# A change to a kernel

A Trainium2 kernel in raw Bass. Each change is traced through the code before it is run; then its result is given, and at the end why.

## The inputs

From the reference program:

~~~python
D_MODEL = 2048
BATCH = 1
SEQ = 256
DEPTH = 2
CHUNK = 64
EPS = 1e-6
A_BLOCK = 128
A_GROUPS = 4
A_WIDTH = D_MODEL // 2
A_GROUP_DIM = A_WIDTH // A_GROUPS
B_WINDOWS = (2, 4, 8, 16)
B_GROUPS = len(B_WINDOWS)
B_WIDTH = D_MODEL // 2
B_GROUP_DIM = B_WIDTH // B_GROUPS
EVEN_IN = 2 * A_WIDTH + B_WIDTH
EVEN_MIX = A_WIDTH + B_WIDTH
C_HEADS = 16
C_HEAD_DIM = 128
C_WIDTH = C_HEADS * C_HEAD_DIM
Q_BLOCK = 128
ODD_IN = 3 * C_WIDTH + C_HEADS
D_FF = 5632
CONV_WIDTH = 3
N_EVEN = (DEPTH + 1) // 2
N_ODD = DEPTH // 2
kernel_name = 'hybrid_gmlp_pool_fox_encoder'
_drawn_inputs = setup_inputs
def setup_inputs(seed: int = 0) -> dict:
    key = jax.random.key(seed)
    ks = jax.random.split(key, 20)
    f32 = jnp.float32
    def nrm(k, shape, scale):
        return jax.random.normal(k, shape, f32) * scale
    return {
        'x': nrm(ks[0], (BATCH, SEQ, D_MODEL), 1.0),
        'norm_mix_g': 1.0 + nrm(ks[1], (DEPTH, D_MODEL), 0.05),
        'norm_ffn_g': 1.0 + nrm(ks[2], (DEPTH, D_MODEL), 0.05),
        'final_norm_g': 1.0 + nrm(ks[3], (D_MODEL,), 0.05),
        'w_in_even': nrm(ks[4], (N_EVEN, D_MODEL, EVEN_IN), D_MODEL ** -0.5),
        'ln_v_g': 1.0 + nrm(ks[5], (N_EVEN, A_GROUPS, A_GROUP_DIM), 0.05),
        'ln_v_b': nrm(ks[6], (N_EVEN, A_GROUPS, A_GROUP_DIM), 0.02),
        'w_spatial': nrm(ks[7], (N_EVEN, A_GROUPS, A_BLOCK, A_BLOCK), A_BLOCK ** -0.5),
        'b_spatial': 1.0 + nrm(ks[8], (N_EVEN, A_GROUPS, A_BLOCK), 0.1),
        'w_pool': nrm(ks[9], (N_EVEN, B_GROUPS, B_GROUP_DIM, B_GROUP_DIM), B_GROUP_DIM ** -0.5),
        'pool_scale': 1.0 + nrm(ks[10], (N_EVEN, B_WIDTH), 0.1),
        'w_out_even': nrm(ks[11], (N_EVEN, EVEN_MIX, D_MODEL), EVEN_MIX ** -0.5),
        'w_in_odd': nrm(ks[12], (N_ODD, D_MODEL, ODD_IN), D_MODEL ** -0.5),
        'b_forget': jax.random.uniform(ks[13], (N_ODD, C_HEADS), f32, 1.0, 5.0),
        'w_out_odd': nrm(ks[14], (N_ODD, C_WIDTH, D_MODEL), C_WIDTH ** -0.5),
        'w_up': nrm(ks[15], (DEPTH, D_MODEL, 2 * D_FF), D_MODEL ** -0.5),
        'conv_w': nrm(ks[16], (DEPTH, CONV_WIDTH, 2 * D_FF), CONV_WIDTH ** -0.5),
        'conv_b': nrm(ks[17], (DEPTH, 2 * D_FF), 0.02),
        'w_down': nrm(ks[18], (DEPTH, D_FF, D_MODEL), D_FF ** -0.5),
    }
def setup_inputs(seed=0):
    import zlib
    import numpy as np
    out = dict(_drawn_inputs(seed))
    spreads = {}
    factors = {'ln_v_g': 3.074, 'ln_v_b': 7.312, 'conv_b': 3.409}
    for name, (base, spread) in spreads.items():
        noise = np.random.default_rng([zlib.crc32(name.encode()), seed]).standard_normal(out[name].shape)
        drawn = base * np.exp(spread * noise) if base else spread * noise
        out[name] = __import__('jax').numpy.asarray(drawn.astype(out[name].dtype))
    for name, factor in factors.items():
        out[name] = (out[name] * factor).astype(out[name].dtype)
    return out
~~~

## The kernel

This version passes the check below. Parts that the changes do not touch are left out, as marked.

~~~python
from contextlib import ExitStack
import concourse.bass as bass
from concourse import mybir
ALU = mybir.AluOpType
ACT = mybir.ActivationFunctionType
F32 = mybir.dt.float32
F32R = mybir.dt.float32r
AX_X = mybir.AxisListType.X
P = 128
RING = 4
LEAD = 3
PIECE = 2048
KC = 16
TOK = 256
# ... lines 15 to 20 left out
def build(nc, x_in, norm_mix_g, norm_ffn_g, final_norm_g, w_in_even, ln_v_g, ln_v_b, w_spatial,
          b_spatial, w_pool, pool_scale, w_out_even, w_in_odd, b_forget, w_out_odd, w_up, conv_w,
          conv_b, w_down, out, c_dram):
    D = x_in.shape[2]
    FF = w_down.shape[1]
    HEADS = b_forget.shape[1]
    FT = FF // P
    GROUP = 4
    NG = FT // GROUP
    AW = D // 2
    AG = ln_v_g.shape[1]
    GD = AW // AG
# ... lines 33 to 40 stand in the diff
    N_OUT1 = N_MIX1 + 48
    N_END = N_FFN[1] + 12 * NG
    OUT0_ORDER = [(c, q) for c in range(4) for q in (2, 3, 0, 1)]
    OUT1_ORDER = [(0, 0), (0, 1), (0, 2), (1, 0), (1, 1), (1, 2), (0, 3), (1, 3)] + \
                 [(c, q) for c in (2, 3) for q in range(4)]
    Q_POOL, Q_U, Q_WPOOL = 0, [4, 9, 10, 11], 5
    Q_FFN = [12, 12 + 4 * NG + 16]
# ... lines 48 to 55 left out
    W_IN0, W_OUT0, W_IN1, W_OUT1 = (by_rows(w[0]) for w in (w_in_even, w_out_even, w_in_odd, w_out_odd))
    W_UP = [by_rows(w_up[l]) for l in range(2)]
    W_DOWN = [by_rows(w_down[l]) for l in range(2)]
    W_POOL = w_pool[0].rearrange("g (k p) n -> p (g k) n", p=P)
    X_IN = x_in[0].rearrange("(t p) d -> p t d", p=P)
    OUT = out[0].rearrange("(t p) d -> p t d", p=P)
    with ExitStack() as ctx:
        def sb(name, shape, dt=F32):
            return ctx.enter_context(nc.sbuf_tensor(name, shape, dt))
        def sem(name):
            return ctx.enter_context(nc.semaphore(name))
        psT = ctx.enter_context(nc.psum_tensor("ps_turned", [P, 4, 512], F32))
        psA = ctx.enter_context(nc.psum_tensor("ps_straight", [P, 4, 512], F32))
        x = sb("x", [P, 2, D])
        H = sb("h_split", [P, KC, 2 * TOK], F32R)
        Y = sb("y_split", [P, KC, 2 * TOK], F32R)
        raw = sb("w_raw", [P, RING, PIECE])
        wh = sb("w_high", [P, RING, PIECE], F32R)
        wl = sb("w_low", [P, RING, PIECE], F32R)
        wf_split = sb("wf_split", [P, 2, KC * HEADS], F32R)
        cols = sb("feature_columns", [P, 88])
        taps = sb("conv_columns", [P, 2, 4, 2 * FT])
        ident = sb("ident", [P, P])
        ones = sb("ones", [P, P])
        rstdT = sb("rstd_rows", [P, TOK])
        diag = sb("diag", [P, 2, P])
        small = sb("small", [P, 160])
        causal = sb("causal", [P, P])
        work = sb("work", [P, 5760])
# ... lines 85 to 87 left out
        vsum, vmu, vsq, vvar, vsd, vrr, vnt = (small[:, 24 + 8 * i:32 + 8 * i] for i in range(7))
        rmax, nmax, rsum, rinv = (small[:, 80 + 2 * i:82 + 2 * i] for i in range(4))
        cq = small[:, 88:120].rearrange("p (t h) -> p t h", t=2)
# ... lines 91 to 98 stand in the diff
        pp, pa, pb = (work[:, 4096 + 544 * i:4640 + 544 * i].rearrange("p (m t) -> p m t", m=2) for i in range(3))
        w_sp = work[:, 4640:5152].rearrange("p (g s) -> p g s", g=AG)
        ub = work[:, 4640:5152].rearrange("p (m t) -> p m t", m=2)
        gt = work[:, 5184:5696].rearrange("p (m t) -> p m t", m=2)
# ... lines 103 to 109 left out
        bf = work[:, 3456:3472]
# ... lines 111 to 113 left out
        wf_raw = work[:, 4864:5120]
# ... lines 115 to 118 left out
        s_raw = [sem(f"raw_landed{i}") for i in range(RING)]
        s_x = [sem(f"x_landed{i}") for i in range(4)]
        s_rows = sem("rows_landed")
        s_conv = sem("conv_rows_landed")
        s_sp = sem("spatial_landed")
        s_bs = sem("spatial_bias_landed")
        s_wf = sem("forget_weights_landed")
        s_fg = sem("final_gain_landed")
        s_high = sem("high_ready")
        s_low = sem("low_ready")
        s_used = sem("piece_used")
        s_const = sem("constants_ready")
        s_vec = sem("vectors_turned")
        s_cols = sem("columns_ready")
        s_spT = sem("spatial_turned")
        s_WT = sem("spatial_weights_ready")
        s_wsum = sem("spatial_sums_done")
        s_wsr = sem("spatial_sums_read")
        s_wp = sem("pool_product_done")
        s_turn = sem("x_turned")
        s_turn_hi = sem("turned_high")
        s_turned = sem("h_ready")
# ... lines 141 to 143 left out
        s_diag = sem("diag_ready")
        s_bc = sem("rstd_spread")
        s_rstd = sem("rstd_ready")
        s_spare = sem("low_half_copied")
        s_added = sem("panel_added")
        s_xadd = sem("x_added")
        s_z = sem("z_ready")
# ... lines 151 to 157 left out
        s_plo = sem("pooled_low")
# ... lines 159 to 165 left out
        s_yalo = sem("ya_low")
# ... lines 167 to 172 left out
        s_actlo = sem("act_low")
        s_wfs = sem("forget_weights_split")
# ... lines 175 to 197 left out
        s_vc = sem("vector_chain")
        s_ac = sem("scalar_chain")
        def quad(w, q, c):
# ... lines 201 to 206 stand in the diff
            def load(c, src, r=0):
                if not (isinstance(r, int) and c < RING):
                    sp.wait_ge(s_low, at(c - RING + 1, 12, r))
# ... lines 210 to 228 stand in the diff
                B = N_FFN[l]
                def panels(c, g, pair, r=0):
                    for j, first in enumerate((0, FF)):
                        for k in range(2):
                            col = value(sp, at(512 * g + 256 * pair + first, 512, r))
                            load(c + 2 * j + k, W_UP[l][:, 8 * k:8 * k + 8, bass.ds(col, 256)], r)
                def down(c, g, r=0):
# ... lines 236 to 242 stand in the diff
                    down(B + 12, 0, r)
                    panels(B + 16, 1, 1, r)
                panels(B + 116, NG - 1, 0)
                panels(B + 120, NG - 1, 1)
# ... lines 247 to 264 left out
            for n in range(4):
                sp.wait_ge(s_fin, n + 1)
                sp.dma_start(OUT[:, :, 512 * n:512 * n + 512], x[:, :, 512 * n:512 * n + 512]).then_inc(s_out, 16)
            sp.wait_ge(s_out, 64)
        @block.gpsimd
        def _(pool):
            pool.memset(ident[:, :], 0.0).then_inc(s_const, 1)
# ... lines 272 to 274 left out
            pool.memset(ones[:, :], 1.0).then_inc(s_const, 1)
# ... lines 276 to 308 left out
        def _(a):
            def fenced(ins, s, count):
                ins.then_inc(s, 1)
                a.wait_ge(s, count)
            chain = [0]
            def link(ins):
                chain[0] += 1
                fenced(ins, s_ac, chain[0])
            def high(c, r=0):
                s = c % RING
                if isinstance(r, int) and c >= N_END:
                    return
                a.wait_ge(s_raw[s], at(16 * (c // RING + 1), 16 * 12 // RING, r))
                if not (isinstance(r, int) and c < RING):
                    a.wait_ge(s_used, at(c - RING + 1, 12, r))
                a.activation(wh[:, s, :], raw[:, s, :], ACT.Copy).then_inc(s_high, 1)
            def copy_low_half(q, slot, c, r=0, bank=None):
                if c is not None:
                    a.wait_ge(s_used, at(c + 1, 12, r))
                if not (isinstance(r, int) and q == 0):
                    a.wait_ge(s_added, at(q, 4, r))
                src = psT[:, 2 * slot:2 * slot + 2, TOK:] if bank is None else psA[:, bank:bank + 2, TOK:]
                fenced(a.activation(spare, src, ACT.Copy), s_spare, at(q + 1, 4, r))
            def squares(s, n):
                if s == 0:
                    a.wait_ge(s_x[n], 16)
                else:
                    a.wait_ge(s_xadd, X_READY[s] + n + 1)
                    if n == 0:
                        a.wait_ge(s_added, Q_READY[s])
                for t in range(2):
                    ins = a.activation(spare.rearrange("p m t -> p (m t)"), x[:, t, 512 * n:512 * n + 512], ACT.Square,
                                       accum_out=ssq[:, t, n:n + 1])
                    if t == 0:
                        link(ins)
                fenced(ins, s_sq, 4 * s + n + 1)
            def turned_high(s, n):
# ... lines 346 to 352 stand in the diff
            def root(s):
                a.wait_ge(s_ms, s + 1)
                fenced(a.activation(sd, ms, ACT.Sqrt), s_sd, s + 1)
            a.dma_start(rows[0:32, :], norm_mix_g.rearrange("l (m p) -> (l m) p", p=P)).then_inc(s_rows, 16)
            a.dma_start(rows[32:64, :], norm_ffn_g.rearrange("l (m p) -> (l m) p", p=P)).then_inc(s_rows, 16)
            a.dma_start(rows[64:72, :], pool_scale[0].rearrange("(m p) -> m p", p=P)).then_inc(s_rows, 16)
            a.dma_start(rows[72:80, :], ln_v_g[0].rearrange("g (m p) -> (g m) p", p=P)).then_inc(s_rows, 16)
            a.dma_start(rows[80:88, :], ln_v_b[0].rearrange("g (m p) -> (g m) p", p=P)).then_inc(s_rows, 16)
            for l in range(2):
                a.dma_start(conv_rows[:, l, 0:3, :], conv_w[l].rearrange("j (m p) -> m j p", p=P)).then_inc(s_conv, 16)
# ... lines 363 to 381 stand in the diff
                        ins = a.activation(z[:, t, 512 * c + GD * g:512 * c + GD * g + GD],
                                           psA[:, 2 * c + t, GD * g:GD * g + GD], ACT.Gelu,
                                           scale=rstd[:, t:t + 1], accum_out=vsum[:, i:i + 1])
                fenced(ins, s_z, c + 1)
# ... lines 386 to 397 left out
            def yb_high(j):
                a.wait_ge(s_added, Q_WPOOL + j + 1)
# ... lines 400 to 406 left out
            def ya_high(j):
                a.wait_ge(s_ya, j + 1)
                if j == 0:
                    a.wait_ge(s_used, N_WPOOL + 1)
                fenced(a.activation(Y[:, 2 * j:2 * j + 2, 0:TOK], ub, ACT.Copy), s_yahi, j + 1)
            for n in range(N_OUT0 + 16):
                k = n - N_OUT0
# ... lines 414 to 419 stand in the diff
                    z_squares(n - 8)
# ... lines 421 to 446 stand in the diff
                if k >= 4 and k % 4 == 0:
                    squares(1, k // 4 - 1)
            def scale_last_tap(l, j, g, r=0):
                q = 44 * l + 4 * g + j
                a.wait_ge(s_up, at(q + 1, 4, r))
                if j % 2 == 0 and q >= 2:
                    a.wait_ge(s_act, at(q // 2, 2, r))
                for m in range(2):
                    i = at(2 * (j // 2) + m + 4 * g + FT * (j % 2), 4, r)
                    ins = a.activation(cc[j % 2][:, m, :], up[:, m, 2:], ACT.Identity,
                                       scale=taps[:, l, 2, bass.ds(i, 1)], bias=taps[:, l, 3, bass.ds(i, 1)])
                fenced(ins, s_tap, at(q + 1, 4, r))
            def silu(l, pair, g, r=0):
                q = 44 * l + 4 * g + 2 * pair
                a.wait_ge(s_conved, at(q + 1, 4, r))
                fenced(a.activation(cc[0], cc[0], ACT.Silu), s_silu, at(q // 2 + 1, 2, r))
            def act_high(l, pair, g, free, r=0, to=0):
                i = 22 * l + 2 * g + pair
                a.wait_ge(s_act, at(i + 1, 2, r))
                a.wait_ge(s_used, at(free + 1, 12, r))
                y = 4 * to + 2 * pair
                fenced(a.activation(Y[:, y:y + 2, 0:TOK], act, ACT.Copy), s_acthi, at(i + 1, 2, r))
            def ffn(l):
                B, Q, s = N_FFN[l], Q_FFN[l], 1 + 2 * l
                for k in range(8):
                    if k == 0:
# ... lines 473 to 487 stand in the diff
                        if k == 0:
                            scale_last_tap(l, 3, 0, r)
# ... lines 490 to 500 left out
                        if k in (1, 3, 9, 11):
                            j = {1: 0, 3: 1, 9: 2, 11: 3}[k]
                            copy_low_half(Q + 4 + j, j % 2, c + k, r)
                c, g = B + 116, NG - 1
                for k in range(16):
                    if k == 0:
# ... lines 507 to 512 stand in the diff
                        silu(l, k // 4, g)
                    if k == 5:
# ... lines 515 to 522 left out
                    if k == 10 and l == 1:
                        a.wait_ge(s_actlo, 4 * NG)
                        a.dma_start(final_g, final_norm_g.unsqueeze(0).to_broadcast([P, D])).then_inc(s_fg, 16)
# ... lines 526 to 535 stand in the diff
                fenced(a.activation(probs[:, P:3 * P], probs[:, P:3 * P], ACT.Exp, bias=nmax[:, 1:2],
                                    accum_out=rsum[:, 1:2]), s_exp, at(hh + 1, 4, r))
            def head_probsT(hh, bank, r=0):
# ... lines 539 to 546 left out
            def heads_of_group(first, r=0):
                c = N_MIX1 + 12 * first
                for k in range(12):
                    hh = 4 * first
                    if first == 0 and k == 0:
                        turned_high(2, 2)
# ... lines 553 to 560 stand in the diff
                        fenced(a.activation(fe, fe, ACT.Ln, bias=1.0), s_fe, 1)
                    if first and k in (0, 2, 4):
                        head_probsT(hh - 3 + k // 2, psA[:, 3, :], r)
# ... lines 564 to 570 left out
                    if k == 5:
                        a.wait_ge(s_used, at(c + 4, 12, r))
                        if first == 0:
                            a.wait_ge(s_rstd, 3)
# ... lines 575 to 610 left out
        def _(ve):
            def fenced(ins, s, count):
                ins.then_inc(s, 1)
                ve.wait_ge(s, count)
            chain = {"n": 0, "r": 0, "step": 0}
            def link(ins):
                chain["n"] += 1
                fenced(ins, s_vc, at(chain["n"], chain["step"], chain["r"]))
            def low(c, r=0):
                if isinstance(r, int) and c >= N_END:
                    return
                s = c % RING
                ve.wait_ge(s_high, at(c + 1, 12, r))
                if not (isinstance(r, int) and c < RING):
                    ve.wait_ge(s_used, at(c - RING + 1, 12, r))
                ve.tensor_tensor(wl[:, s, :], raw[:, s, :], wh[:, s, :].bitcast(F32), ALU.subtract).then_inc(s_low, 1)
# ... lines 627 to 636 left out
            def turned_low(s, n):
                for kk in range(4):
                    k = 4 * n + kk
# ... lines 640 to 646 stand in the diff
            def add_to_x(i, n, c, r=0):
                ve.wait_ge(s_used, at(c + 1, 12, r))
# ... lines 649 to 652 left out
            def mean_square(s):
                ve.wait_ge(s_sq, 4 * s + 4)
                link(ve.tensor_reduce(ms, ssq, AX_X, ALU.add))
                fenced(ve.tensor_scalar(ms, ms, 1.0 / D, EPS, ALU.mult, ALU.add), s_ms, s + 1)
# ... lines 657 to 662 left out
            def spread_rstd(s):
                ve.wait_ge(s_sd, s + 1)
                refined_rsqrt(rstd, ms, sd, rr, nt)
                for t in range(2):
                    ins = ve.tensor_scalar(diag[:, t, :], ident[:, :], rstd[:, t:t + 1], None, ALU.mult)
# ... lines 668 to 694 stand in the diff
                add_halves(pp[:, :, 16:], Q_POOL + j, j % 2)
                link(per_token(pp[:, :, 16:], rstdT[:, :]))
                src, bufs = pp, [pb, pa] if j % 2 else [pa, pb]
                if j > 0:
                    ve.wait_ge(s_phi, j)
                for i in range(j + 1):
                    sh, dst = 1 << i, bufs[i % 2]
                    lo = 2 * sh if i < j else 16
# ... lines 703 to 737 left out
            for n in range(N_OUT0 + 16):
                k = n - N_OUT0
# ... lines 740 to 745 stand in the diff
                if n == 9:
                    ve.wait_ge(s_zsq, 2)
                    fenced(ve.tensor_scalar(vvar, vsq, 1.0 / GD, EPS, ALU.mult, ALU.add), s_var, 1)
                if n == 11:
                    ve.wait_ge(s_zsd, 1)
                    refined_rsqrt(vrr, vvar, vsd, vrr, vnt)
                    for t in range(2):
                        for g in range(AG):
# ... lines 754 to 771 stand in the diff
                    split_low(0, ub, s_yahi, 1, s_yalo)
# ... lines 773 to 780 stand in the diff
                if k >= 0 and k % 4 == 3:
                    add_to_x(A_OUT0 + k // 4, k // 4, n)
            def take_up(l, j, g, r=0):
                q = Q_FFN[l] + 4 * g + j
                add_halves(up[:, :, 2:], q, j % 2, r)
                fenced(per_token(up[:, :, 2:], rstdT[:, :]), s_up, at(44 * l + 4 * g + j + 1, 4, r))
            def conv(l, j, g, r=0):
                q, c = 44 * l + 4 * g + j, cc[j % 2]
                ve.wait_ge(s_tap, at(q + 1, 4, r))
                for back in (1, 2):
                    for m in range(2):
                        i = at(2 * (j // 2) + m + 4 * g + FT * (j % 2), 4, r)
                        ins = ve.scalar_tensor_tensor(
                            out=c[:, m, :], in0=up[:, m, 2 - back:TOK + 2 - back],
                            scalar=taps[:, l, 2 - back, bass.ds(i, 1)], in1=c[:, m, :], op0=ALU.mult, op1=ALU.add)
                        if back == 1 and m == 1:
                            link(ins)
                fenced(ins, s_conved, at(q + 1, 4, r))
# ... lines 799 to 807 left out
            def ffn(l):
                B, s = N_FFN[l], 1 + 2 * l
                for k in range(8):
                    if k == 0:
                        turned_low(s, 3)
# ... lines 813 to 820 stand in the diff
                        act_low(l, 0, 0)
# ... lines 822 to 829 stand in the diff
                    for k in range(12):
                        if k == 0:
                            conv(l, 3, 0, r)
# ... lines 833 to 851 left out
                for k in range(16):
# ... lines 853 to 856 left out
                        act_low(l, 1, g - 1)
                    if k in (2, 4, 6, 8):
# ... lines 859 to 864 stand in the diff
                        act_low(l, 1, g, to=1)
                    if k >= 14 and l == 0:
# ... lines 867 to 904 left out
            def heads_of_group(first, r=0):
                c, hh = N_MIX1 + 12 * first, 4 * first
                for k in range(12):
                    if first == 0 and k == 0:
# ... lines 909 to 917 stand in the diff
                    if first and k in (1, 3):
                        head_logits(hh - 2 + k // 2, psA[:, 2, :], r)
# ... lines 920 to 981 left out
        def _(pe):
            def turned_half(c, k, slot, acts, r=0):
                s = c % RING
                hi = wh[:, s, :].rearrange("p (k n) -> p k n", k=8)
                lo = wl[:, s, :].rearrange("p (k n) -> p k n", k=8)
                pe.wait_ge(s_low, at(c + 1, 12, r))
                for m in range(2):
                    bank = psT[:, 2 * slot + m, :]
                    for kk in range(8):
                        K = 8 * k + kk
                        pe.matmul(bank, hi[:, kk, P * m:P * m + P], acts[:, K, :], start=(K == 0), stop=False,
                                  skip_group_check=True)
                        ins = pe.matmul(bank[:, TOK:], lo[:, kk, P * m:P * m + P], acts[:, K, 0:TOK], start=False,
                                        stop=(K == KC - 1), skip_group_check=True)
                ins.then_inc(s_used, 1)
            def straight_quad(c, slot, acts, k0, first, last, r=0):
                s = c % RING
                hi = wh[:, s, :].rearrange("p (k n) -> p k n", k=4)
                lo = wl[:, s, :].rearrange("p (k n) -> p k n", k=4)
                pe.wait_ge(s_low, at(c + 1, 12, r))
                for t in range(2):
                    bank = psA[:, 2 * slot + t, :]
# ... lines 1004 to 1009 left out
                ins.then_inc(s_used, 1)
            def transpose_x(s, n):
                if n < 2:
                    if s:
                        pe.wait_ge(s_added, Q_READY[s])
                        if s == 3:
                            pe.wait_ge(s_attlo, HEADS)
                else:
                    pe.wait_ge(s_turned, 4 * s + n - 1)
                if s:
                    pe.wait_ge(s_xadd, X_READY[s] + n + 1)
                else:
# ... lines 1022 to 1099 stand in the diff
                    for g in range(AG):
                        for m in range(2):
                            for b in range(2):
# ... lines 1103 to 1106 left out
            for n, (c, q) in enumerate(OUT0_ORDER):
# ... lines 1108 to 1111 left out
                if c == 0:
                    pe.wait_ge(s_yblo if q >= 2 else s_yalo, 2 * (q % 2) + 2)
# ... lines 1114 to 1116 left out
            def panel(l, g, j, c, r=0):
                q = Q_FFN[l] + 4 * g + j
                if g or j >= 2 or not isinstance(r, int):
                    pe.wait_ge(s_added, at(q - 1, 4, r))
                for k in range(2):
                    turned_half(c + k, k, j % 2, H, r)
            def down(l, g, c, r=0, frm=0, transposes=False):
                if frm:
                    pe.wait_ge(s_actlo, 22 * l + 2 * g + 2)
                else:
                    pe.wait_ge(s_actlo, at(22 * l + 2 * g + 2, 2, r))
# ... lines 1128 to 1132 left out
                        transpose_x(2, n - 1)
            def ffn(l):
                B, s = N_FFN[l], 1 + 2 * l
# ... lines 1136 to 1145 stand in the diff
                    panel(l, 1, 0, B + 8, r)
                    panel(l, 1, 1, B + 10, r)
                    down(l, 0, B + 12, r)
# ... lines 1149 to 1155 left out
            def scores(hh, bank, group, r=0):
# ... lines 1157 to 1165 left out
                pe.matmul(bank[:, P:3 * P], qT[:, m, P:TOK], kT[:, m, :], start=False, stop=True,
                          skip_group_check=True).then_inc(s_sc, 1)
# ... lines 1168 to 1174 left out
            def attend(hh, bank, group, r=0):
# ... lines 1176 to 1180 left out
                pe.matmul(bank[:, P:TOK], v[:, 1, f:f + P], probsT[:, TOK:3 * P], start=False, stop=True,
                          skip_group_check=True).then_inc(s_att, 1)
            def forget_sums():
                pe.wait_ge(s_wfs, 2)
# ... lines 1185 to 1289 left out
~~~

## The check

Each version is built for the chip and then run in the instruction-level simulator with its race detector on. The run must end, and the outputs must be finite and agree with the reference within bounds. A version can fail by a data race, a semaphore race, a deadlock, NaN or inf, wrong values, a read of memory that it has not written, or a refusal by the build. The simulator fills memory that was never written with NaN and refuses most reads of bytes that still belong to an earlier tile.

## Change 1, to the kernel above

~~~diff
--- before.py
+++ after.py
@@ -33,8 +33,8 @@
     assert (D, FF, GD, HEADS) == (2048, 5632, 256, 16) and x_in.shape[1] == TOK
     N_V0 = 0
     N_POOL = 8
-    N_U = [16, 19, 21, 23]
-    N_WPOOL = 18
+    N_U = [(16, 17), (18, 20), (21, 22), (23, 24)]
+    N_WPOOL = 19
     N_OUT0 = 25
     N_FFN = [41, 41 + 132 + 64]
     N_MIX1 = N_FFN[0] + 12 * NG
@@ -91,8 +91,8 @@
         inv_count = small[:, 120:136]
         spare = work[:, 3584:4096].rearrange("p (m t) -> p m t", m=2)
         z = work[:, 0:2048].rearrange("p (t d) -> p t d", t=2)
-        rows = work[0:88, 0:128]
-        conv_rows = work[0:2 * FT, 128:1152].rearrange("p (l j c) -> p l j c", l=2, j=4)
+        rows = work[0:88, 5184:5312]
+        conv_rows = work[0:2 * FT, 2048:3072].rearrange("p (l j c) -> p l j c", l=2, j=4)
         WT = work[:, 2048:2560].rearrange("p (g t) -> p g t", g=AG)
         WTsum = work[:, 2560:3072].rearrange("p (g t) -> p g t", g=AG)
         bs = work[:, 3072:3584].rearrange("p (g t) -> p g t", g=AG)
@@ -201,6 +201,9 @@
             return w[:, 4 * q:4 * q + 4, 512 * c:512 * c + 512]
         def half(w, k, c):
             return w[:, 8 * k:8 * k + 8, c:c + 256]
+        def turned_bank(s, n, kk):
+            ps, b = (psA, 0) if n == 3 and s in (1, 3) else (psT, 2 * (n % 2))
+            return ps[:, b + kk // 2, TOK * (kk % 2):TOK * (kk % 2) + TOK]
         block = ctx.enter_context(nc.Block())
         @block.sync
         def _(sp):
@@ -210,19 +213,20 @@
                 kk = src.shape[1]
                 sp.dma_start(raw[:, c % RING, :].rearrange("p (k n) -> p k n", k=kk), src)\
                     .then_inc(s_raw[c % RING], 16)
-            for n in range(4):
-                sp.dma_start(x[:, :, 512 * n:512 * n + 512], X_IN[:, :, 512 * n:512 * n + 512]).then_inc(s_x[n], 16)
             for c in range(2):
                 for q in range(4):
+                    if c == 0:
+                        sp.dma_start(x[:, :, 512 * q:512 * q + 512], X_IN[:, :, 512 * q:512 * q + 512])\
+                            .then_inc(s_x[q], 16)
                     load(N_V0 + 4 * c + q, quad(W_IN0, q, 2 + c))
             for j in range(4):
                 for k in range(2):
                     load(N_POOL + 2 * j + k, half(W_IN0, k, 2 * AW + 256 * j))
             for j in range(4):
                 for k in range(2):
-                    load(N_U[j] + k, half(W_IN0, k, 256 * j))
-                if j == 0:
-                    load(N_WPOOL, W_POOL)
+                    if N_U[j][k] == N_WPOOL + 1:
+                        load(N_WPOOL, W_POOL)
+                    load(N_U[j][k], half(W_IN0, k, 256 * j))
             for n, (c, q) in enumerate(OUT0_ORDER):
                 load(N_OUT0 + n, quad(W_OUT0, q, c))
             def load_ffn(l):
@@ -236,7 +240,9 @@
                     row = value(sp, at(4 * g, 4, r))
                     for n in range(4):
                         load(c + n, W_DOWN[l][:, bass.ds(row, 4), 512 * n:512 * n + 512], r)
-                panels(B, 0, 0)
+                for k in range(2):
+                    for j in range(2):
+                        load(B + 2 * k + j, half(W_UP[l], k, FF * j))
                 panels(B + 4, 0, 1)
                 with sp.Fori(0, NG - 2) as r:
                     panels(B + 8, 1, 0, r)
@@ -346,7 +352,7 @@
                 a.wait_ge(s_turn, 4 * s + n + 1)
                 for kk in range(4):
                     k = 4 * n + kk
-                    ins = a.activation(H[:, k, 0:TOK], psT[:, 2 * (n % 2) + kk // 2, TOK * (kk % 2):TOK * (kk % 2) + TOK],
+                    ins = a.activation(H[:, k, 0:TOK], turned_bank(s, n, kk),
                                        ACT.Copy, scale=cols[:, GAIN[s] + k:GAIN[s] + k + 1])
                     if kk % 2:
                         fenced(ins, s_turn_hi, 8 * s + 2 * n + kk // 2 + 1)
@@ -363,19 +369,15 @@
                 a.dma_start(conv_rows[:, l, 3, :], conv_b[l].rearrange("(m p) -> m p", p=P)).then_inc(s_conv, 16)
             a.dma_start(w_sp, w_spatial[0].rearrange("g t s -> t g s")).then_inc(s_sp, 16)
             a.dma_start(bs, b_spatial[0:1, :, :].to_broadcast([P, AG, P])).then_inc(s_bs, 16)
-            for n in range(4):
-                squares(0, n)
             a.wait_ge(s_cols, 1)
             for n in range(4):
                 turned_high(0, n)
-            for n in range(LEAD):
-                high(n)
-            root(0)
+                if n < LEAD:
+                    high(n)
             def gelu_v(c):
                 a.wait_ge(s_used, N_V0 + 4 * c + 4)
                 if c == 0:
-                    a.wait_ge(s_rstd, 1)
-                    a.wait_ge(s_cols, 3)
+                    a.wait_ge(s_diag, 1)
                 for t in range(2):
                     for g in range(2):
                         i = 4 * t + 2 * c + g
@@ -414,6 +416,11 @@
                 if k >= 0 and k % 4 == 1 and k > 4:
                     turned_high(1, k // 4 - 1)
                 high(n + LEAD)
+                if n in (0, 1):
+                    squares(0, 2 * n)
+                    squares(0, 2 * n + 1)
+                if n == 1:
+                    root(0)
                 if n in (3, 7):
                     gelu_v(n // 4)
                 if n in (8, 9):
@@ -421,26 +428,26 @@
                 if n == 10:
                     a.wait_ge(s_var, 1)
                     fenced(a.activation(vsd, vvar, ACT.Sqrt), s_zsd, 1)
-                if N_POOL <= n < N_U[0] and n % 2:
+                if N_POOL <= n < N_POOL + 8 and n % 2:
                     copy_low_half(Q_POOL + n // 2 - 4, (n // 2) % 2, n)
-                if N_POOL + 2 <= n <= N_U[0] and n % 2 == 0:
+                if N_POOL + 2 <= n <= N_POOL + 8 and n % 2 == 0:
                     pooled_high(n // 2 - 5)
-                if n == N_U[0] + 1:
+                if n == N_U[0][1]:
                     copy_low_half(Q_U[0], 0, n)
-                if n == N_WPOOL:
-                    for j in range(4):
+                if n in (N_WPOOL - 1, N_WPOOL):
+                    for j in (0, 1) if n < N_WPOOL else (2, 3):
                         if j < 3:
                             a.wait_ge(s_wp, j + 1)
                         copy_low_half(Q_WPOOL + j, 0, n if j == 3 else None, bank=2 * (j % 2))
                         yb_high(j)
-                if n == N_U[1] + 1:
+                if n == N_U[1][1]:
                     gelu_u(0)
                     ya_high(0)
                     copy_low_half(Q_U[1], 1, n)
                     gelu_u(1)
                     ya_high(1)
-                if n in (N_U[2] + 1, N_U[3] + 1):
-                    j = 2 if n == N_U[2] + 1 else 3
+                if n in (N_U[2][1], N_U[3][1]):
+                    j = 2 if n == N_U[2][1] else 3
                     copy_low_half(Q_U[j], j % 2, n)
                     gelu_u(j)
                     ya_high(j)
@@ -473,15 +480,16 @@
                         squares(s, 3)
                         turned_high(s, 3)
                         root(s)
-                    if k in (2, 4, 6):
-                        scale_last_tap(l, k // 2 - 1, 0)
-                    if k in (3, 7):
-                        silu(l, k // 4, 0)
+                    if k in (3, 4, 6):
+                        scale_last_tap(l, {3: 0, 4: 1, 6: 2}[k], 0)
+                    if k in (4, 7):
+                        silu(l, k // 7, 0)
                     if k == 5:
                         act_high(l, 0, 0, B - 1)
                     high(B + k + LEAD)
-                    if k % 2:
-                        copy_low_half(Q + k // 2, (k // 2) % 2, B + k)
+                    if k in (2, 3, 5, 7):
+                        j = {2: 0, 3: 1, 5: 2, 7: 3}[k]
+                        copy_low_half(Q + j, j % 2, B + k)
                 with a.Fori(0, NG - 2) as r:
                     c = B + 8
                     for k in range(12):
@@ -507,6 +515,14 @@
                         scale_last_tap(l, 3, g - 1)
                     if k == 1:
                         act_high(l, 1, g - 1, c - 5)
+                    if l == 0 and k == 2:
+                        a.wait_ge(s_yalo, 4)
+                        a.dma_start(wf_raw.rearrange("p (k h) -> p k h", k=KC), W_IN1[:, :, 3 * D:3 * D + HEADS])\
+                            .then_inc(s_wf, 16)
+                        a.dma_start(bf, b_forget.to_broadcast([P, HEADS])).then_inc(s_wf, 16)
+                    if l == 0 and k == 10:
+                        a.wait_ge(s_wf, 32)
+                        fenced(a.activation(wf_split[:, 0, :], wf_raw, ACT.Copy), s_wfs, 1)
                     if k in (2, 4, 6, 8):
                         scale_last_tap(l, k // 2 - 1, g)
                     if k in (3, 7):
@@ -526,10 +542,6 @@
                     if k >= 13:
                         squares(s + 1, k - 13)
             ffn(0)
-            a.wait_ge(s_added, Q_FFN[0] + 4 * NG)
-            a.wait_ge(s_actlo, 22)
-            a.dma_start(wf_raw.rearrange("p (k h) -> p k h", k=KC), W_IN1[:, :, 3 * D:3 * D + HEADS]).then_inc(s_wf, 16)
-            a.dma_start(bf, b_forget.to_broadcast([P, HEADS])).then_inc(s_wf, 16)
             def head_exp(hh, r=0):
                 a.wait_ge(s_mx, at(hh + 1, 4, r))
                 a.activation(probs[:, 0:P], probs[:, 0:P], ACT.Exp, bias=nmax[:, 0:1], accum_out=rsum[:, 0:1])
@@ -553,8 +565,6 @@
                         squares(2, 3)
                         turned_high(2, 3)
                         root(2)
-                        a.wait_ge(s_wf, 32)
-                        fenced(a.activation(wf_split[:, 0, :], wf_raw, ACT.Copy), s_wfs, 1)
                     if first == 0 and k == 2:
                         a.wait_ge(s_fl, 1)
                         link(a.activation(fe, fe, ACT.Exp))
@@ -640,7 +650,7 @@
                     if kk % 2 == 0:
                         ve.wait_ge(s_turn_hi, 8 * s + 2 * n + kk // 2 + 1)
                     ins = ve.scalar_tensor_tensor(
-                        out=H[:, k, TOK:], in0=psT[:, 2 * (n % 2) + kk // 2, TOK * (kk % 2):TOK * (kk % 2) + TOK],
+                        out=H[:, k, TOK:], in0=turned_bank(s, n, kk),
                         scalar=cols[:, GAIN[s] + k:GAIN[s] + k + 1], in1=H[:, k, 0:TOK].bitcast(F32),
                         op0=ALU.mult, op1=ALU.subtract)
                 fenced(ins, s_turned, 4 * s + n + 1)
@@ -668,27 +678,21 @@
                 fenced(ins, s_diag, s + 1)
             def take_rstd(s):
                 ve.wait_ge(s_bc, s + 1)
-                fenced(ve.tensor_copy(rstdT[:, :], psA[:, 3, 0:TOK]), s_rstd, s + 1)
+                bank = psA[:, 3, :] if s else psT[:, 1, :]
+                fenced(ve.tensor_copy(rstdT[:, :], bank[:, 0:TOK]), s_rstd, s + 1)
             ve.wait_ge(s_vec, 1)
             fenced(ve.tensor_copy(cols[:, :], psA[:, 0, 0:88]), s_cols, 1)
-            for l in range(2):
-                ve.wait_ge(s_vec, l + 2)
-                fenced(ve.tensor_copy(taps[:, l, :, :], psA[:, 1 + l, 0:4 * 2 * FT].rearrange("p (j m) -> p j m", j=4)),
-                       s_cols, l + 2)
             for n in range(4):
                 turned_low(0, n)
-            for n in range(LEAD):
-                low(n)
-            mean_square(0)
-            spread_rstd(0)
-            ve.wait_ge(s_spT, 1)
-            ve.wait_ge(s_bs, 16)
-            link(ve.tensor_copy(WT, psA[:, 3, :].rearrange("p (g t) -> p g t", g=AG)))
-            fenced(ve.memset(WT[64:P, :, 0:64], 0.0), s_WT, 1)
-            take_rstd(0)
-            ve.wait_ge(s_wsum, 1)
-            fenced(ve.tensor_copy(WTsum, psA[:, 2, :].rearrange("p (g t) -> p g t", g=AG)), s_wsr, 1)
-            link(ve.memset(pp[:, :, 0:16], 0.0))
+                if n < LEAD:
+                    low(n)
+            def spatial_weights():
+                for l in range(2):
+                    ve.wait_ge(s_vec, l + 2)
+                    link(ve.tensor_copy(taps[:, l, :, :], psT[:, 2 + l, 0:4 * 2 * FT].rearrange("p (j m) -> p j m", j=4)))
+                ve.wait_ge(s_spT, 1)
+                link(ve.tensor_copy(WT, psT[:, 0, :].rearrange("p (g t) -> p g t", g=AG)))
+                fenced(ve.memset(WT[64:P, :, 0:64], 0.0), s_WT, 1)
             ve.wait_ge(s_const, 4)
             def pool_windows(j):
                 W = 2 << j
@@ -740,6 +744,17 @@
                 if k >= 0 and k % 4 == 1 and k > 4:
                     turned_low(1, k // 4 - 1)
                 low(n + LEAD)
+                if n == 1:
+                    mean_square(0)
+                    spread_rstd(0)
+                if n == 4:
+                    spatial_weights()
+                if n == 5:
+                    take_rstd(0)
+                    ve.wait_ge(s_wsum, 1)
+                    fenced(ve.tensor_copy(WTsum, psT[:, 0, :].rearrange("p (g t) -> p g t", g=AG)), s_wsr, 1)
+                    link(ve.memset(pp[:, :, 0:16], 0.0))
+                    ve.wait_ge(s_bs, 16)
                 if n == 8:
                     ve.wait_ge(s_z, 2)
                     fenced(ve.tensor_scalar(vmu, vsum, -1.0 / GD, None, ALU.mult), s_mu, 1)
@@ -754,18 +769,18 @@
                             i, zg = 4 * t + g, z[:, t, GD * g:GD * g + GD]
                             ins = ve.tensor_scalar(zg, zg, vmu[:, i:i + 1], vrr[:, i:i + 1], ALU.add, ALU.mult)
                     fenced(ins, s_zn, 1)
-                if N_POOL <= n < N_U[0] and n % 2:
+                if N_POOL <= n < N_POOL + 8 and n % 2:
                     pool_windows(n // 2 - 4)
-                if N_POOL + 2 <= n <= N_U[0] and n % 2 == 0:
+                if N_POOL + 2 <= n <= N_POOL + 8 and n % 2 == 0:
                     j = n // 2 - 5
                     split_low(2 * j, pa[:, :, 16:], s_phi, j + 1, s_plo)
-                if n == N_U[0] + 1:
+                if n == N_U[0][1]:
                     add_halves(gt, Q_U[0], 0)
-                if n == N_WPOOL:
-                    for j in range(4):
+                if n in (N_WPOOL - 1, N_WPOOL):
+                    for j in (0, 1) if n < N_WPOOL else (2, 3):
                         add_halves(ub, Q_WPOOL + j, 0, bank=2 * (j % 2))
                         yb_low(j)
-                if n == N_U[1] + 1:
+                if n == N_U[1][1]:
                     fenced(ve.tensor_tensor(ub, gt, rstdT[:, :].unsqueeze(1).to_broadcast([P, 2, TOK]), ALU.mult),
                            s_u, 1)
                     gate(0)
@@ -773,8 +788,8 @@
                     u_ready(1)
                     gate(1)
                     split_low(2, ub, s_yahi, 2, s_yalo)
-                if n in (N_U[2] + 1, N_U[3] + 1):
-                    j = 2 if n == N_U[2] + 1 else 3
+                if n in (N_U[2][1], N_U[3][1]):
+                    j = 2 if n == N_U[2][1] else 3
                     u_ready(j)
                     gate(j)
                     split_low(2 * j, ub, s_yahi, j + 1, s_yalo)
@@ -813,8 +828,8 @@
                         link(ve.memset(up[:, :, 0:2], 0.0))
                         mean_square(s)
                         spread_rstd(s)
-                    if k in (2, 4, 6):
-                        conv(l, k // 2 - 1, 0)
+                    if k in (3, 4, 6):
+                        conv(l, {3: 0, 4: 1, 6: 2}[k], 0)
                     if k == 4:
                         product(l, 0, 0)
                     if k == 5:
@@ -822,8 +837,8 @@
                     low(B + k + LEAD)
                     if k == 1:
                         take_rstd(s)
-                    if k % 2:
-                        take_up(l, k // 2, 0)
+                    if k in (2, 3, 5, 7):
+                        take_up(l, {2: 0, 3: 1, 5: 2, 7: 3}[k], 0)
                 with ve.Fori(0, NG - 2) as r:
                     c, before = B + 8, chain["n"]
                     chain.update(r=r, step=FFN_LINKS)
@@ -859,6 +874,10 @@
                         conv(l, k // 2 - 1, g)
                     if k in (4, 8):
                         product(l, k // 4 - 1, g)
+                    if l == 0 and k == 10:
+                        ve.wait_ge(s_wfs, 1)
+                        fenced(ve.tensor_tensor(wf_split[:, 1, :], wf_raw, wf_split[:, 0, :].bitcast(F32), ALU.subtract),
+                               s_wfs, 2)
                     if k == 5:
                         act_low(l, 0, g, to=1)
                     if k == 9:
@@ -909,9 +928,6 @@
                         turned_low(2, 2)
                         turned_low(2, 3)
                         mean_square(2)
-                        ve.wait_ge(s_wfs, 1)
-                        fenced(ve.tensor_tensor(wf_split[:, 1, :], wf_raw, wf_split[:, 0, :].bitcast(F32), ALU.subtract),
-                               s_wfs, 2)
                         spread_rstd(2)
                     if first and k in (1, 3, 5):
                         head_low(hh - 3 + k // 2, psA[:, 3, :], r)
@@ -1022,78 +1038,78 @@
                     pe.wait_ge(s_x[n], 16)
                 for kk in range(4):
                     for t in range(2):
-                        at_col = TOK * (kk % 2) + P * t
-                        ins = pe.transpose(psT[:, 2 * (n % 2) + kk // 2, at_col:at_col + P],
+                        ins = pe.transpose(turned_bank(s, n, kk)[:, P * t:P * t + P],
                                            x[:, t, 512 * n + P * kk:512 * n + P * kk + P], ident[:, :])
                 ins.then_inc(s_turn, 1)
             def spread(s):
                 pe.wait_ge(s_diag, s + 1)
+                bank = psA[:, 3, :] if s else psT[:, 1, :]
                 for t in range(2):
-                    ins = pe.matmul(psA[:, 3, P * t:P * t + P], ones[:, :], diag[:, t, :], start=(t == 0), stop=True,
+                    ins = pe.matmul(bank[:, P * t:P * t + P], ones[:, :], diag[:, t, :], start=(t == 0), stop=True,
                                     skip_group_check=True)
                 ins.then_inc(s_bc, 1)
             pe.wait_ge(s_const, 3)
             pe.wait_ge(s_rows, 16 * 5)
-            pe.transpose(psA[:, 0, 0:88], rows, ident[0:88, 0:88]).then_inc(s_vec, 1)
-            for n in range(2):
-                transpose_x(0, n)
-            pe.wait_ge(s_conv, 16 * 4)
-            for l in range(2):
-                for j in range(4):
-                    ins = pe.transpose(psA[:, 1 + l, 2 * FT * j:2 * FT * j + 2 * FT], conv_rows[:, l, j, :],
-                                       ident[0:2 * FT, 0:2 * FT])
-                ins.then_inc(s_vec, 1)
-            for n in range(2, 4):
-                transpose_x(0, n)
-            pe.wait_ge(s_sp, 16)
-            for g in range(AG):
-                ins = pe.transpose(psA[:, 3, P * g:P * g + P], w_sp[:, g, :], ident[:, :])
-            ins.then_inc(s_spT, 1)
+            pe.transpose(psA[:, 2, 0:88], rows, ident[0:88, 0:88]).then_inc(s_vec, 1)
+            transpose_x(0, 0)
+            transpose_x(0, 1)
             for c in range(2):
                 for q in range(4):
                     n = N_V0 + 4 * c + q
                     if c == 0:
                         pe.wait_ge(s_turned, q + 1)
-                    if n == N_V0:
-                        pe.wait_ge(s_cols, 3)
-                    if n == N_V0 + 4:
-                        pe.wait_ge(s_wsr, 1)
                     straight_quad(n, c, H, 4 * q, q == 0, q == 3)
-                    if n == N_V0:
+                    if n in (0, 1):
+                        transpose_x(0, n + 2)
+                    if n == 3:
+                        pe.wait_ge(s_conv, 16 * 4)
+                        for l in range(2):
+                            for j in range(4):
+                                ins = pe.transpose(psT[:, 2 + l, 2 * FT * j:2 * FT * j + 2 * FT], conv_rows[:, l, j, :],
+                                                   ident[0:2 * FT, 0:2 * FT])
+                            ins.then_inc(s_vec, 1)
+                        pe.wait_ge(s_sp, 16)
+                        for g in range(AG):
+                            ins = pe.transpose(psT[:, 0, P * g:P * g + P], w_sp[:, g, :], ident[:, :])
+                        ins.then_inc(s_spT, 1)
+                        spread(0)
+                    if n == 4:
                         pe.wait_ge(s_WT, 1)
-                        spread(0)
-                        ins = pe.matmul(psA[:, 2, :], ones[:, :], WT.rearrange("p g t -> p (g t)"), start=True, stop=True)
-                        ins.then_inc(s_wsum, 1)
-            pe.wait_ge(s_turned, 4)
+                        pe.matmul(psT[:, 0, :], ones[:, :], WT.rearrange("p g t -> p (g t)"), start=True, stop=True)\
+                            .then_inc(s_wsum, 1)
+            pe.wait_ge(s_wsr, 1)
             for j in range(4):
                 for k in range(2):
                     if j >= 2 and k == 0:
                         pe.wait_ge(s_added, Q_POOL + j - 1)
                     turned_half(N_POOL + 2 * j + k, k, j % 2, H)
+            def pool_product(g):
+                s = N_WPOOL % RING
+                hi = wh[:, s, :].rearrange("p (k n) -> p k n", k=8)
+                lo = wl[:, s, :].rearrange("p (k n) -> p k n", k=8)
+                if g == 0:
+                    pe.wait_ge(s_low, N_WPOOL + 1)
+                    pe.wait_ge(s_z, 2)
+                if g >= 2:
+                    pe.wait_ge(s_added, Q_WPOOL + g - 1)
+                pe.wait_ge(s_plo, g + 1)
+                for m in range(2):
+                    bank = psA[:, 2 * (g % 2) + m, :]
+                    for kk in range(2):
+                        K = 2 * g + kk
+                        pe.matmul(bank, hi[:, K, P * m:P * m + P], Y[:, K, :], start=(kk == 0), stop=False,
+                                  skip_group_check=True)
+                        ins = pe.matmul(bank[:, TOK:], lo[:, K, P * m:P * m + P], Y[:, K, 0:TOK], start=False,
+                                        stop=(kk == 1), skip_group_check=True)
+                ins.then_inc(s_wp if g < 3 else s_used, 1)
             for j in range(4):
                 for k in range(2):
+                    if j == 1:
+                        pool_product(2 * k)
+                        pool_product(2 * k + 1)
                     if k == 0:
                         pe.wait_ge(s_added, [Q_POOL + 3, Q_POOL + 4, Q_U[0] + 1, Q_U[1] + 1][j])
-                    turned_half(N_U[j] + k, k, j % 2, H)
-                if j == 0:
-                    s = N_WPOOL % RING
-                    hi = wh[:, s, :].rearrange("p (k n) -> p k n", k=8)
-                    lo = wl[:, s, :].rearrange("p (k n) -> p k n", k=8)
-                    pe.wait_ge(s_low, N_WPOOL + 1)
-                    pe.wait_ge(s_z, 2)
-                    for g in range(4):
-                        pe.wait_ge(s_plo, g + 1)
-                        if g >= 2:
-                            pe.wait_ge(s_added, Q_WPOOL + g - 1)
-                        for m in range(2):
-                            bank = psA[:, 2 * (g % 2) + m, :]
-                            for kk in range(2):
-                                K = 2 * g + kk
-                                pe.matmul(bank, hi[:, K, P * m:P * m + P], Y[:, K, :], start=(kk == 0), stop=False,
-                                          skip_group_check=True)
-                                ins = pe.matmul(bank[:, TOK:], lo[:, K, P * m:P * m + P], Y[:, K, 0:TOK], start=False,
-                                                stop=(kk == 1), skip_group_check=True)
-                        ins.then_inc(s_wp if g < 3 else s_used, 1)
+                    turned_half(N_U[j][k], k, j % 2, H)
                 if j == 1:
                     pe.wait_ge(s_zn, 1)
                     pe.wait_ge(s_added, Q_WPOOL + 4)
@@ -1136,10 +1152,12 @@
                 pe.wait_ge(s_turned, 4 * s + 3)
                 turned_half(B, 0, 0, H)
                 transpose_x(s, 3)
+                turned_half(B + 1, 0, 1, H)
                 pe.wait_ge(s_turned, 4 * s + 4)
-                turned_half(B + 1, 1, 0, H)
+                turned_half(B + 2, 1, 0, H)
                 spread(s)
-                for j in range(1, 4):
+                turned_half(B + 3, 1, 1, H)
+                for j in range(2, 4):
                     panel(l, 0, j, B + 2 * j)
                 pe.wait_ge(s_rstd, s + 1)
                 with pe.Fori(0, NG - 2) as r:
~~~

### Trace

1. The hunks, in order.
- Constants: `N_U` becomes pairs (16,17), (18,20), (21,22), (23,24), and `N_WPOOL` moves from 18 to 19.
- Views: `rows` moves to work columns 5184:5312, and `conv_rows` to 2048:3072.
- `turned_bank`: psA banks 0 and 1 for n=3 with s in (1,3), otherwise psT.
- sync: x loads interleave with the first pieces, the `N_U` loads follow the pairs, and the first FFN panels are reordered by k.
- scalar: `turned_high` uses `turned_bank`; `squares(0)` and `root(0)` move to n=0 and n=1; `gelu_v` waits on `s_diag`; pool products split over n=18 and 19; the FFN schedule shifts; forget weights load in FFN tail k=2 and are split at k=10.
- vector: `turned_low`, `take_rstd(0)` from psT bank 1, `spatial_weights` at n=4, WTsum at n=5, and matching shifts.
- PE: the vector transpose goes to psA bank 2; conv and spatial transposes, `spread(0)` and the sums go to psT; pool products interleave with `N_U[1]`; FFN pieces are reordered.

2. Moved `rows`. It shares bytes with `gt` (5184:5696). `gt` is first written at n=17 by `add_halves(gt, Q_U[0], 0)`. The only read of `rows` is the first transpose, which precedes `s_vec` 1, and the vector queue waits on that before its loop. Closed.

3. Moved `conv_rows`. Columns 2048:3072 are exactly WT plus WTsum. Are they overwritten before the PE reads them? `spatial_weights` runs `ve.wait_ge(s_vec, l + 2)` for l=0,1, so it reaches 3 before `ve.tensor_copy(WT, ...)`. Each `s_vec` increment sits on the last transpose of its layer, and the Trainium skill (TensorE page) says matmuls complete in program order. Closed.

4. Does moving the z work earlier collide? z is columns 0:2048, which no longer hold `rows` or `conv_rows`. `gelu_v(0)` waits for `s_used` 4 and `s_diag` 1. `spread_rstd(0)` calls `refined_rsqrt(rstd, ...)` before it writes diag, so rstd is ready.

5. Does the opening stall? At n=0 and n=1 the scalar queue runs high(3), squares 0 and 1, high(4) with `s_used` >= 1, squares 2 and 3, then `root(0)`, which needs `s_ms` 1. The vector queue at n=1 runs low(4), then `mean_square(0)` on `s_sq` 4, then `spread_rstd(0)` on `s_sd` 1. The PE at n=3 waits for `s_diag` 1 only inside `spread(0)`, after quad 3. At n=4 the vector queue first needs high(7), which needs `s_used` 4, already given by quad 3. Then `s_WT` releases the PE's sum, and n=5 reads psT bank 0 and gives `s_wsr` 1. No cycle.

6. psT reuse in the opening. Conv transposes write banks 2 and 3 after quad 3, which waited for `s_turned` 4, so both reads of x's last part are done. `spread(0)` writes bank 1 and w_sp bank 0, freed by the same wait. The sum rewrites bank 0 only after `s_WT`, which follows the copy of WT out of it. Pool panels start after `pe.wait_ge(s_wsr, 1)`, which the vector queue gives after `take_rstd(0)`. Ordered.

7. The vector transpose, and who reads it. The PE now has:
`pe.transpose(psA[:, 2, 0:88], rows, ident[0:88, 0:88]).then_inc(s_vec, 1)`.
It previously wrote `psA[:, 0, 0:88]`. The consumer is an unchanged context line:
`ve.wait_ge(s_vec, 1)` then `fenced(ve.tensor_copy(cols[:, :], psA[:, 0, 0:88]), s_cols, 1)`.
Writer: psA bank 2, columns 0 to 87. Reader: psA bank 0, columns 0 to 87. Does anything else fill bank 0 first?

8. Candidates for writing psA bank 0 before `s_cols` 1. On the PE, what precedes the read is that transpose (bank 2) and `transpose_x(0, 0)` and `(0, 1)`. For s=0 `turned_bank` gives psT, because s must be 1 or 3 for psA. Next comes `straight_quad(0, 0, ...)`, which does write psA banks 0 and 1, but it waits for `s_turned` 1. That comes from `turned_low(0, 0)`, issued on the vector queue after the fenced copy, and it also waits for `s_turn_hi`, whose `turned_high` follows `a.wait_ge(s_cols, 1)`. So quad 0 cannot run before the copy has ended.

9. Could another engine supply the bytes? The Trainium skill (PSUM page) says GpSimd and DMA cannot touch PSUM, so only PE, scalar and vector remain. The printed scalar prologue only issues DMAs before its `s_cols` wait, and the vector queue's first printed statement after its helper definitions is this wait. Bank 0 therefore holds nothing the kernel has written when all 128 partitions of its first 88 columns are read. The bank that holds the gains, 2, is read by nobody; `straight_quad(4, 1, ...)` later overwrites it.

10. Consequence downstream: `cols` holds the norm gains, pool scale and layer-norm gains. In NaN-filled memory, `turned_high(0, 0)` would scale by NaN and fill H. The read itself comes first. It is not a race, because steps 8 and 9 show that no unordered write of bank 0 exists.

11. Pool products. Before piece 18 run products 0 and 1, before piece 20 products 2 and 3. Product 3 raises `s_used` from 19 to 20, matching index 19. Product 2 waits for `s_added` 6, which the vector queue gives at n=18 through `add_halves(ub, 5, ...)`. The scalar queue at n=18 needs high(21) with `s_used` 18, already met by piece 17. Closed.

12. FFN head. Pieces go panel 0 k=0, panel 1 k=0, panel 0 k=1, panel 1 k=1, and sync loads `B + 2 * k + j` accordingly; panel 0 ends at k=2 and panel 1 at k=3, where `take_up` j=0 and j=1 stand. Consistent. The moved forget-weight load waits for `s_yalo` 4; the use of 4864:5120 during the FFN is in lines left out, so nothing is claimed.

13. Weighing. Step 7 is certain on every schedule and met at the first vector compute instruction, ahead of any arithmetic on its result. NaN would follow as an effect if the simulator let the read go on, so E is the next possibility. The forecast is a failure by a read of PSUM never written.

Verdict before the run: it reads memory that it has not written, or goes out of bounds (chance of passing: 3 in 100).

### Result

The version read memory that it had not written, or went out of bounds.

~~~text
RuntimeError: Attempt to read data for psum tensor ps_straight (id: 2) accessed memory that's uninitialized
~~~

## Trying a fix

Step 7 of the trace found this fault. The message's `ps_straight` is `psA`, and the uninitialized data is its bank 0, columns 0 to 87, read for `cols`. The changed transpose fills bank 2, so the reader has to follow it there, which keeps the changed placement.

~~~diff
--- before.py
+++ after.py
@@ -682,5 +682,5 @@
                 fenced(ve.tensor_copy(rstdT[:, :], bank[:, 0:TOK]), s_rstd, s + 1)
             ve.wait_ge(s_vec, 1)
-            fenced(ve.tensor_copy(cols[:, :], psA[:, 0, 0:88]), s_cols, 1)
+            fenced(ve.tensor_copy(cols[:, :], psA[:, 2, 0:88]), s_cols, 1)
             for n in range(4):
                 turned_low(0, n)
~~~

The copy now reads the 88 columns that the transpose before `s_vec` 1 wrote. Bank 2 is next written by piece 4, after `s_turned` 4, which the vector queue gives after the fenced copy. No count or space changes. The risk is a second fault that the early stop hid, above all in the moved forget-weight load at 4864:5120 or the reordered FFN head, whose left-out lines cannot be checked. Chance of passing: 90 in 100.

The patched version passed the check.

The pass confirms that reading bank 2 cures the fault on the simulator; the patched version was not run on a chip. It adds no wait and gives up no overlap and no part of the change. Putting the transpose back in `psA` bank 0 would also serve, since `straight_quad(0, 0, ...)` writes there only after `s_turned` 1, but would undo a line of the change. No run tested the other hunks alone.

## Why change 1 failed

A semaphore orders a reader behind a writer but says nothing about the bank, so both have to name the same one. That a read of memory never written is refused comes from the check and the message. Before the change the transpose and the copy both named bank 0.

A chip would be harmed too (not run): the Trainium skill's PSUM page says PSUM data persists between kernels and reads 0.0 in a fresh process, so `cols` would hold no gains.

The trace in hindsight. Steps 7, 8 and 9 decided it and hold. Step 2 names `gt` but leaves out `pb`, columns 5184:5728, which also covers `rows`; the pool windows can use it, and the same `s_vec` 1 wait comes first. Step 12 leaves open the use of columns 4864:5120 during the FFN, which is in lines left out, and step 11 takes the `s_added` count from `add_halves`, whose body is not printed. The patched version keeps all of these lines and passed, so the simulator met no fault in them.

To carry over. When a change moves a PSUM result to another bank, find every reader of the old bank, including unchanged lines between hunks, and compare the bank index as well as the semaphore.
